# A change to a kernel

A Trainium2 kernel in Tile. Each change is traced through the code before it is run; then its result is given, and at the end why.

## The inputs

From the reference program:

~~~python
D_MODEL = 2048
BATCH = 1
SEQ = 256
DEPTH = 1
N_META = 16
BLOCK = 128
PAD = BLOCK - N_META
MIX_W = D_MODEL
GROUP_W = MIX_W // 4
SSM_W = GROUP_W
SSM_H = 16
SSM_G = SSM_W // SSM_H
SSM_P = 64
ML_HEADS = 4
ML_DH = GROUP_W // ML_HEADS
ML_CONV = 4
FX_HEADS = 4
FX_DH = GROUP_W // FX_HEADS
POOL_WINDOWS = (2, 4, 8, 16)
POOL_GW = GROUP_W // len(POOL_WINDOWS)
D_FF = 4 * D_MODEL
EPS = 1e-6
NEG = -1e30
IN_SPLIT = (SSM_W, GROUP_W, GROUP_W, GROUP_W, GROUP_W, ML_HEADS, ML_HEADS, GROUP_W, GROUP_W, GROUP_W, FX_HEADS, GROUP_W)
IN_COLS = sum(IN_SPLIT)
F32 = jnp.float32
_first_inputs = first_inputs
_narrow_inputs = first_inputs
DEPTH_2 = 2
MLA_HEADS = 8
MLA_NOPE_DIM = 128
MLA_ROPE_DIM = 64
MLA_V_DIM = 128
Q_LORA_RANK = 512
KV_LORA_RANK = 256
MLA_WIDTH = MLA_HEADS * MLA_V_DIM
RET_HEADS = 8
RET_QK_DIM = 128
RET_V_DIM = 128
RET_WIDTH = RET_HEADS * RET_V_DIM
RET_CHUNK = 128
MIX_WIDTH = MLA_WIDTH + RET_WIDTH
D_FF_2 = 4 * D_MODEL
Q_BLOCK = 128
def setup_inputs(seed=0):
    out = dict(first_inputs(seed))
    for name, value in second_inputs(seed + 1).items():
        if name != "x":
            out[name + "_2"] = value
    return out
def setup_inputs(seed=0):
    import zlib
    import numpy as np
    out = dict(_drawn_inputs(seed))
    spreads = {}
    factors = {'attn_norm_2': 8.0,
     'q_norm_2': 8.0,
     'kv_norm_2': 8.0,
     'w_uq_2': 4.157,
     'beta_attn_2': 64.0,
     'beta_ret_2': 8.0,
     'mlp_norm_2': 8.0,
     'final_norm_2': 7.726}
    for name, (base, spread) in spreads.items():
        noise = np.random.default_rng([zlib.crc32(name.encode()), seed]).standard_normal(out[name].shape)
        drawn = base * np.exp(spread * noise) if base else spread * noise
        out[name] = __import__('jax').numpy.asarray(drawn.astype(out[name].dtype))
    for name, factor in factors.items():
        out[name] = (out[name] * factor).astype(out[name].dtype)
    return out
~~~

## The kernel

This version passes the check below. Parts that the changes do not touch are left out, as marked.

~~~python
import math
import numpy as np
import concourse.bacc as bacc
import concourse.bass as bass
import concourse.tile as tile
from concourse import mybir
from concourse.bass_utils import run_bass_kernel_spmd
F32 = mybir.dt.float32
F32R = mybir.dt.float32r
I32 = mybir.dt.int32
AF = mybir.ActivationFunctionType
ALU = mybir.AluOpType
PSUM = bass.MemoryType.PSUM
P = 128
D = 2048
NK = D // P
T = 256
META = 16
L = T + META
# ... lines 20 to 23 left out
RB = ((0, META), (META, META + P), (META + P, L))
VEC = {}
_off = 0
for _n, _w in (
    ("g_pre_mix", 16), ("g_pre_ffn", 16), ("attn_norm0", 16), ("attn_norm1", 16),
# ... lines 29 to 31 left out
    ("lam_re", 16), ("lam_im", 16), ("log_dt", 16), ("gate_b", 1),
):
    VEC[_n] = (_off, _off + _w)
    _off += _w
NVEC = _off
CST = {}
# ... lines 38 to 44 stand in the diff
NCST = _off
class Kern:
    def __init__(self, tc, io):
        self.tc, self.nc, self.io = tc, tc.nc, io
        self.n = 0
    def nm(self, s):
        self.n += 1
        return f"{s}_{self.n}"
    def g(self, w=L, dt=F32):
        return self.gp.tile([P, w], dt, tag="g", name=self.nm("g"))
    def z2(self):
        return self.zp.tile([P, 512], F32, tag="z2", name=self.nm("z"), bufs=3)
    def mixed(self, k):
        self.mix[k] = self.g(T, F32R), self.g(T, F32R)
        return self.mix[k]
# ... lines 60 to 69 stand in the diff
    def cst(self, name, p0=0, p1=P):
        a, b = CST[name]
        return self.csts[p0:p1, a:b]
    def queue(self, aps):
        r = range(len(self.wlist), len(self.wlist) + len(aps))
        self.wlist.extend(aps)
        return list(r)
    def prefetch(self, i):
        nc = self.nc
        while self.wprep < len(self.wlist) and self.wprep <= i:
            j = self.wprep
            with self.tc.high_priority(self.boost):
                raw = self.wp.tile([P, 2048], F32, tag="wraw", name=f"wr{j}", bufs=self.rawbufs)
                nc.sync.dma_start(raw, self.wlist[j])
                hi = self.wp.tile([P, 2048], F32R, tag="whi", name=f"wh{j}", bufs=self.wbufs)
                lo = self.wp.tile([P, 2048], F32R, tag="wlo", name=f"wl{j}", bufs=self.wbufs)
                nc.scalar.copy(hi, raw)
                nc.vector.tensor_tensor(lo, raw, hi.bitcast(F32), op=ALU.subtract)
# ... lines 88 to 92 left out
    def split(self, hi, lo, src, scale=None, scale_is_vec=False):
        nc = self.nc
        if scale is None:
            nc.scalar.copy(hi, src)
            nc.vector.tensor_tensor(lo, src, hi.bitcast(F32), op=ALU.subtract)
        else:
            nc.scalar.activation(hi, src, AF.Copy, scale=scale)
            nc.vector.scalar_tensor_tensor(lo, src, scale, hi.bitcast(F32), op0=ALU.mult, op1=ALU.subtract)
    def dense_t(self, out, w, cols, xh, xl, kts):
        mm = self.nc.tensor.matmul
        hi, lo = w
        for j, k in enumerate(kts):
# ... lines 105 to 108 left out
    def dense_n(self, outs, w, xh, xl, ks, first, last, nt=512, c0=0, cs=512):
        mm = self.nc.tensor.matmul
        hi, lo = w
        for j, k in enumerate(ks):
            c = c0 + j * cs
            for tb, o in enumerate(outs):
# ... lines 115 to 137 left out
    def bcast_cols(self, out, cols):
        nc = self.nc
        pst = self.ps(out.shape[1])
        for col, rows, a, b in cols:
            dg = self.g(P)
            nc.vector.tensor_scalar(dg[:rows, :rows], self.cst("ident", 0, rows)[:, :rows], col, None, op0=ALU.mult)
            nc.tensor.matmul(pst[:, a:b], self.ones[:rows, :P], dg[:rows, :rows], start=True, stop=True)
# ... lines 145 to 151 stand in the diff
        self.vecs = self.cp.tile([P, NVEC], F32, name="vecs")
        self.ones = self.cp.tile([P, P], F32, name="ones")
        self.halfpi = self.cp.tile([P, 1], F32, name="halfpi")
        self.xh = self.xp.tile([P, NK, L], F32R, name="xh")
        self.xl = self.xp.tile([P, NK, L], F32R, name="xl")
        nc.scalar.dma_start(self.vecs, self.io["vecs"])
        nc.vector.memset(self.ones, 1.0)
        nc.vector.memset(self.halfpi, math.pi / 2)
    def xhk(self, a=0, b=L):
# ... lines 161 to 163 left out
    def exp_parts(self, x, n):
        nc = self.nc
        tt, ts, stt = nc.vector.tensor_tensor, nc.vector.tensor_scalar, nc.vector.scalar_tensor_tensor
        xc, k, r, p, s = (self.sp.tile([P, n], F32, tag="exp%d" % i, name=self.nm("e"), bufs=2) for i in range(5))
        ts(xc, x, -87.0, 88.0, op0=ALU.max, op1=ALU.min)
        ts(k, xc, 1.4426950408889634, None, op0=ALU.mult)
        self.round_turns(k, k)
        stt(r, k, -0.693359375, xc, op0=ALU.mult, op1=ALU.add)
        stt(r, k, 2.12194440e-4, r, op0=ALU.mult, op1=ALU.add)
        ts(p, r, 1.0 / 5040, None, op0=ALU.mult)
        for c in (1.0 / 720, 1.0 / 120, 1.0 / 24, 1.0 / 6, 0.5, 1.0):
            stt(p, p, c, r, op0=ALU.add, op1=ALU.mult)
        ts(s.bitcast(I32), k, 127.0, 8388608.0, op0=ALU.add, op1=ALU.mult)
        return p, s
    def mod2pi(self, x, n, w=None):
        nc = self.nc
        c1 = 6.28125
        c2 = float(np.float32(math.floor((2 * math.pi - c1) * 2 ** 21) / 2 ** 21))
        c3 = 2 * math.pi - c1 - c2
        k = self.sp.tile([P, n], F32, tag="mk%d" % n, name=self.nm("k"), bufs=1)
        nc.vector.tensor_scalar(k, x, 1.0 / (2 * math.pi), None, op0=ALU.mult)
        self.round_turns(k, k)
        for c in (c1, c2, c3):
            nc.vector.scalar_tensor_tensor(x, k, -c, x, op0=ALU.mult, op1=ALU.add)
        nc.vector.tensor_scalar(x, x, 3.1415925, -3.1415925, op0=ALU.min, op1=ALU.max)
    def ssm_scalars(self):
        nc = self.nc
        tt, ts, stt = nc.vector.tensor_tensor, nc.vector.tensor_scalar, nc.vector.scalar_tensor_tensor
        sp = self.sp
        def s():
            self.n += 1
            return sp.tile([P, 16], F32, name=self.nm("sc"), tag=self.nm("sc"), bufs=1)
# ... lines 196 to 198 left out
        stt(dt, p, 1.0, e, op0=ALU.add, op1=ALU.mult)
        x = s()
        tt(x, lre, dt, op=ALU.mult)
        p, e = self.exp_parts(x, 16)
        r, em1 = s(), s()
        stt(r, p, 1.0, e, op0=ALU.add, op1=ALU.mult)
        tt(em1, p, e, op=ALU.mult)
        stt(em1, e, -1.0, em1, op0=ALU.add, op1=ALU.add)
        th = s()
        tt(th, lim, dt, op=ALU.mult)
        self.mod2pi(th, 16)
        ab, sn, cs, hs = s(), s(), s(), s()
        nc.scalar.activation(ab, th, AF.Abs)
        nc.scalar.activation(sn, th, AF.Sin)
        nc.scalar.activation(cs, ab, AF.Sin, bias=self.halfpi, scale=-1.0)
        nc.scalar.activation(hs, th, AF.Sin, scale=0.5)
        f, f16, k = s(), s(), s()
        ts(f, th, 1.0 / (2 * math.pi), None, op0=ALU.mult)
        ts(f16, f, 16.0, None, op0=ALU.mult)
        self.round_turns(k, f16)
        tt(f16, f16, k, op=ALU.subtract)
        nre, nim = s(), s()
        tt(nre, em1, cs, op=ALU.mult)
        tt(hs, hs, hs, op=ALU.mult)
        stt(nre, hs, -2.0, nre, op0=ALU.mult, op1=ALU.add)
        tt(nim, r, sn, op=ALU.mult)
        den, a, b = s(), s(), s()
        tt(den, lre, lre, op=ALU.mult)
        tt(a, lim, lim, op=ALU.mult)
        tt(den, den, a, op=ALU.add)
        nc.vector.reciprocal(den, den)
        cre, cim = s(), s()
        tt(a, nre, lre, op=ALU.mult)
        tt(b, nim, lim, op=ALU.mult)
        tt(a, a, b, op=ALU.add)
        tt(cre, a, den, op=ALU.mult)
        tt(a, nim, lre, op=ALU.mult)
        tt(b, nre, lim, op=ALU.mult)
        tt(a, a, b, op=ALU.subtract)
        tt(cim, a, den, op=ALU.mult)
        self.r, self.f, self.f16 = r, f, f16
        ct = self.gp.tile([P, 2, 16, 32], F32, name="ct", tag="b4", bufs=self.b4)
        nc.scalar.dma_start(ct, self.io["ssm_c"])
        self.cpr = self.gp.tile([P, 16, 32], F32, name="cpr", bufs=1)
        self.cpi = self.gp.tile([P, 16, 32], F32, name="cpi", bufs=1)
        tmp = self.gp.tile([P, 16, 32], F32, name="ctmp", tag="b4", bufs=self.b4)
        br = cre[:, :, None].to_broadcast([P, 16, 32])
        bi = cim[:, :, None].to_broadcast([P, 16, 32])
        tt(self.cpr, ct[:, 0], br, op=ALU.mult)
        tt(tmp, ct[:, 1], bi, op=ALU.mult)
        tt(self.cpr, self.cpr, tmp, op=ALU.subtract)
        tt(self.cpi, ct[:, 0], bi, op=ALU.mult)
        tt(tmp, ct[:, 1], br, op=ALU.mult)
# ... lines 252 to 301 stand in the diff
        nc.vector.scalar_tensor_tensor(y, u[:, META:], self.vec("ssm_d", c), yps[:, :T], op0=ALU.mult, op1=ALU.add)
        nc.scalar.activation(q, y, AF.Square)
        nc.vector.tensor_scalar(q, q, 0.044715, 1.0, op0=ALU.mult, op1=ALU.add)
        nc.vector.tensor_tensor(q, q, y, op=ALU.mult)
        nc.scalar.activation(q, q, AF.Tanh, scale=math.sqrt(2 / math.pi))
        nc.vector.scalar_tensor_tensor(y, q, 1.0, y, op0=ALU.add, op1=ALU.mult)
        self.split(yh, yl, y, scale=0.5)
    def glu(self, chunk, half, yh, yl):
        nc = self.nc
        w = self.weight(chunk)
        for j in range(2):
            n = 2 * half + j
# ... lines 314 to 320 stand in the diff
            self.split(*self.mixed(n), v)
    def gates(self, p, rsb):
        nc = self.nc
        tt, ts, stt = nc.vector.tensor_tensor, nc.vector.tensor_scalar, nc.vector.scalar_tensor_tensor
        f, e, cum = self.g(), self.g(), self.g()
        tt(f, p, rsb, op=ALU.mult)
        ts(f, f, self.vec("gate_b"), None, op0=ALU.add)
        nc.scalar.activation(e, f, AF.Abs)
        nc.scalar.activation(e, e, AF.Exp, scale=-1.0)
        nc.scalar.activation(e, e, AF.Ln, bias=1.0)
        stt(e, f, 0.0, e, op0=ALU.min, op1=ALU.subtract)
        nc.vector.tensor_tensor_scan(cum, self.ones[:, 0:1].to_broadcast([P, L]), e, 0.0, op0=ALU.mult, op1=ALU.add)
        cm, at = self.g()[:4], self.g()[:4]
        self.ncf = self.g()[:4]
        self.negm = self.g()[:4]
        nc.scalar.copy(cm, cum[32:36])
        nc.scalar.mul(self.ncf, cum[64:68], -1.0)
        tt(at, f[0:4], cm, op=ALU.subtract)
        nc.vector.tensor_tensor_scan(self.negm, at, at, 0.0, op0=ALU.max, op1=ALU.max)
        ts(self.negm, self.negm, -1.0, None, op0=ALU.mult)
        tt(cm, self.negm, cm, op=ALU.subtract)
        nc.scalar.activation(cm, cm, AF.Exp)
        pa = self.ps(20)
        id4 = self.cst("ident", 0, 4)[:, :4]
        for j, (a, b) in enumerate(RB):
# ... lines 346 to 349 left out
        nc.scalar.copy(self.am[:META, 0], pa[:META, 0:4])
        nc.scalar.copy(self.am[:, 1:3], pa[:, 4:12].rearrange("p (j h) -> p j h", j=2))
        self.expm = self.small([P, 2, 4], tag="gexpm", bufs=1)
        nc.scalar.copy(self.expm, pa[:, 12:20].rearrange("p (j h) -> p j h", j=2))
    def conv_silu(self, raw, tile_i, n0):
        nc = self.nc
        w = L - n0
        c, th = self.g(w), self.g(w)
        nc.scalar.activation(c, raw[:, 3 + n0:3 + L], AF.Copy, scale=self.vec("conv", 4 * tile_i + 3))
# ... lines 359 to 361 left out
        nc.scalar.activation(th, c, AF.Tanh, scale=0.5)
        nc.vector.scalar_tensor_tensor(c, th, 1.0, c, op0=ALU.add, op1=ALU.mult)
        return c
    def v_nat(self, ps, aug):
        nc = self.nc
        vt = self.g()
        nc.scalar.copy(vt, ps)
        pv = self.ps(3 * P)
        for j, (a, b) in enumerate(RB):
            nc.tensor.transpose(pv[:b - a, j * P:j * P + P], vt[:, a:b], self.cst("ident"))
        v = self.gp.tile([P, 3, P + 1], F32, tag="vn", name=self.nm("vn"), bufs=2)
        for j, (a, b) in enumerate(RB):
            n = b - a
            nc.scalar.activation(v[:n, j, :P], pv[:n, j * P:j * P + P], AF.Copy, scale=self.rs1[:n, j:j + 1])
# ... lines 376 to 378 left out
    def mlstm_head(self, h, q, k, v):
        nc = self.nc
        mm, stt = nc.tensor.matmul, nc.vector.scalar_tensor_tensor
        cs = 0.25 * P ** -0.5
        mask = self.cst("mask_st")
        bc = self.ps(T)
        mm(bc, self.cst("sel", 0, 4)[:, h * P:h * P + P], self.negm[:, META:], start=True, stop=True)
        s0 = self.ps(512)
        mm(s0[:META, :T], k[:, 0:META], q, start=True, stop=True)
        mm(s0[:, T:], k[:, META:META + P], q, start=True, stop=True)
        s1 = self.ps(P)
        mm(s1, k[:, META + P:L], q[:, P:], start=True, stop=True)
        ea, eb, ec = self.g(T), self.g(T), self.g(P)
        nc.scalar.activation(ea[:META], bc[:META], AF.Exp, bias=self.am[:META, 0, h:h + 1])
        stt(eb, bc, self.am[:, 1, h:h + 1], mask, op0=ALU.add, op1=ALU.add)
        nc.scalar.activation(eb, eb, AF.Exp)
        stt(ec, bc[:, P:], self.am[:, 2, h:h + 1], mask[:, :P], op0=ALU.add, op1=ALU.add)
        nc.scalar.activation(ec, ec, AF.Exp)
        stt(ea[:META], s0[:META, :T], cs, ea[:META], op0=ALU.mult, op1=ALU.mult)
        stt(eb, s0[:, T:], cs, eb, op0=ALU.mult, op1=ALU.mult)
        stt(ec, s1, cs, ec, op0=ALU.mult, op1=ALU.mult)
        num = self.ps(2 * (P + 1))
        for j in range(2):
            o = num[:, j * (P + 1):(j + 1) * (P + 1)]
            t = slice(j * P, j * P + P)
            mm(o, ea[:META, t], v[:META, 0], start=True, stop=False)
# ... lines 405 to 408 left out
        nc.scalar.copy(ns, num.rearrange("p (j c) -> p j c", j=2))
        for j in range(2):
            junk = self.g(P)
            nc.scalar.activation(junk, ns[:, j, :P], AF.Square, accum_out=self.mlss[:, j, h:h + 1])
            nc.vector.tensor_copy(self.mlden[:, j, h:h + 1], ns[:, j, P:P + 1])
        return ns
    def mlstm_finish(self, nums, so):
        nc = self.nc
        tt, ts = nc.vector.tensor_tensor, nc.vector.tensor_scalar
# ... lines 418 to 421 left out
        tt(r, r, em, op=ALU.max)
        nc.vector.reciprocal(r, r)
        tt(rr, r, r, op=ALU.mult)
        tt(rr, rr, ss, op=ALU.mult)
        y = self.rms(rr, 8, P)
        sc = self.small([P, 8])
        tt(sc, r, y, op=ALU.mult)
        for h in range(4):
            pt = self.ps(T)
            for j in range(2):
                hs = self.g(P)
                ts(hs, nums[h][:, j, :P], sc[:, 4 * j + h:4 * j + h + 1], None, op0=ALU.mult)
                nc.tensor.transpose(pt[:, j * P:j * P + P], hs, self.cst("ident"))
            x = self.g(T)
            nc.vector.scalar_tensor_tensor(x, so[h], 1.0, pt, op0=ALU.add, op1=ALU.mult)
            self.split(*self.mixed(4 + h), x, scale=self.hmlg[:, h:h + 1])
    def softmax_rows(self, s, ns, mask, scale, normalize):
# ... lines 439 to 442 left out
        nc.vector.tensor_scalar(mx, mx, -scale, None, op0=ALU.mult)
        nc.scalar.activation(p, p, AF.Exp, bias=mx, scale=scale, accum_out=sm)
# ... lines 445 to 448 left out
    def fox_head(self, h, q, k, v):
        nc = self.nc
        mm = nc.tensor.matmul
        id_ = self.cst("ident")
        ps = []
        for j in range(2):
            ns = META + P * (j + 1)
            s = self.ps(ns)
            mm(s, self.cst("sel", 0, 4)[:, h * P:h * P + P], self.ncf[:, :ns], start=True, stop=False)
            mm(s, q[:, j * P:j * P + P], k[:, :ns], start=False, stop=True)
            p, _ = self.softmax_rows(s, ns, self.cst("mask_ts")[:, L - ns:], 1.0, True)
            ps.append(p)
        t0, t1 = self.ps(512), self.ps(P)
        for j in range(2):
            nc.tensor.transpose(t0[:META, j * P:j * P + P], ps[j][:, 0:META], id_)
            nc.tensor.transpose(t0[:, T + j * P:T + j * P + P], ps[j][:, META:META + P], id_)
        nc.tensor.transpose(t1, ps[1][:, META + P:], id_)
        pa, pb, pc = self.g(T), self.g(T), self.g(P)
        nc.scalar.copy(pa[:META], t0[:META, :T])
        nc.vector.tensor_copy(pb, t0[:, T:])
        nc.scalar.copy(pc, t1)
        o = self.ps(T)
        mm(o, v[:META, 0, :P], pa[:META], start=True, stop=False)
        mm(o, v[:, 1, :P], pb, start=False, stop=False)
        mm(o[:, P:], v[:, 2, :P], pc, start=False, stop=True)
        self.split(*self.mixed(8 + h), o)
    def pool(self, i, u, pw):
        nc = self.nc
        w = 2 << i
# ... lines 478 to 488 stand in the diff
        self.split(*self.mixed(12 + i), p, scale=self.vec("pool_scale", i))
    def block1_mix(self):
        nc, io = self.nc, self.io
        tt, stt = nc.vector.tensor_tensor, nc.vector.scalar_tensor_tensor
        self.mix = [None] * NK
        order = PROJ1[:4] + ["gate"] + PROJ1[4:]
        wi = {n: io["w_in"][i] for i, n in enumerate(PROJ1 + ["gate"])}
        chunk = dict(zip(order[:33], self.queue([wi[n] for n in order[:33]])))
        glu_c = self.queue([io["glu_w"][i] for i in range(2)])
        chunk.update(zip(order[33:], self.queue([wi[n] for n in order[33:]])))
        wo_c = self.queue([io["w_out"][cg, kg] for cg in range(4) for kg in self.wo_order])
        xts = []
        def load_x(c):
            xt = self.gp.tile([P, 2, L], F32, tag="b4", name=self.nm("xt"), bufs=self.b4)
            nc.sync.dma_start(xt, io["x_t"][:, 2 * c:2 * c + 2])
            xts.append(xt)
# ... lines 505 to 507 left out
            load_x(c)
        self.prefetch(1)
        for c in range(8):
            if c >= 4:
                load_x(c)
            for k in range(2):
# ... lines 514 to 520 stand in the diff
        for z in range(2):
            c = slice(1024 * z, 1024 * z + 1024)
            xt = self.gp.tile([P, 1024], F32, tag="b4", name=self.nm("xn"), bufs=self.b4)
            nc.scalar.dma_start(xt[:META], io["meta"][:, c])
# ... lines 525 to 531 stand in the diff
        self.rs1 = self.small([P, 3], tag="rs1", bufs=1)
        nc.vector.tensor_copy(self.rs1, rs)
        rsb = self.gp.tile([P, L], F32, name="rsb", bufs=1)
        self.bcast_cols(rsb, [(self.rs1[:b - a, j:j + 1], b - a, a, b) for j, (a, b) in enumerate(RB)])
        self.hglub = self.small([P, 8], tag="hglub", bufs=1)
        nc.vector.tensor_scalar(self.hglub, self.vec("glu_b", 0, 8), 0.5, None, op0=ALU.mult)
        self.hmlg = self.small([P, 4], tag="hmlg", bufs=1)
        nc.vector.tensor_scalar(self.hmlg, self.vec("ml_g", 0, 4), 0.5, None, op0=ALU.mult)
        self.mlss = self.small([P, 2, 4], tag="mlss", bufs=1)
        self.mlden = self.small([P, 2, 4], tag="mlden", bufs=1)
        def proj(name, a=0):
            p = self.dps()[:, :L - a]
            w = self.weight(chunk[name])
# ... lines 545 to 574 stand in the diff
            q = self.conv_silu(evac(f"mq{h}", pad=3), h, META)
            k = self.conv_silu(evac(f"mk{h}", pad=3), 4 + h, 0)
            v = self.v_nat(proj(f"mv{h}"), True)
            o = evac(f"mo{h}", META)
            nc.scalar.activation(o, o, AF.Tanh, scale=0.5)
            so.append(o)
            nums.append(self.mlstm_head(h, q, k, v))
            ssm_group(h)
        self.mlstm_finish(nums, so)
        for h in range(4):
            q = evac(f"fq{h}", META, scale=P ** -0.5)
            k = evac(f"fk{h}")
            v = self.v_nat(proj(f"fv{h}"), False)
            self.fox_head(h, q, k, v)
# ... lines 589 to 598 stand in the diff
        return lambda k: m[k][0], lambda k: m[k][1]
    def to_x(self, cg, gain):
        nc = self.nc
        for k in range(4 * cg, 4 * cg + 4):
            pt = self.ps(T)
            for tb in range(2):
                nc.tensor.transpose(pt[:, tb * P:tb * P + P], self.X[:, tb, k * P:k * P + P], self.cst("ident"))
            self.split(self.xh[:, k, :T], self.xl[:, k, :T], pt, scale=self.vec(gain, k))
    def x_ssq(self, cg, ssq):
        nc = self.nc
        for tb in range(2):
            nc.scalar.activation(self.z2(), self.X[:, tb, 512 * cg:512 * cg + 512], AF.Square,
                                 accum_out=ssq[:, tb, cg:cg + 1])
    def rms_parts(self, ssq):
        s = self.small([P, 2])
        self.nc.vector.tensor_reduce(s, ssq, axis=mybir.AxisListType.X, op=ALU.add)
# ... lines 615 to 617 left out
    def post_norm(self, y, ssq_y, gain):
# ... lines 619 to 621 left out
        for cg in range(4):
            c = slice(512 * cg, 512 * cg + 512)
            for tb in range(2):
                x = self.X[:, tb, c]
# ... lines 626 to 629 left out
    def take(self, cg, src, y, ssq, gi):
        nc = self.nc
        gb = self.z2()
        nc.scalar.dma_start(gb, self.io["g_post"][:, gi, 512 * cg:512 * cg + 512])
        for tb in range(2):
            nc.scalar.activation(self.z2(), src[tb], AF.Square, accum_out=ssq[:, tb, cg:cg + 1])
            nc.vector.tensor_tensor(y(tb, cg), src[tb], gb, op=ALU.mult)
    def ffn(self, up, down, rs, done):
        nc = self.nc
        xh, xl = self.xhk(0, T)
        hht = self.yp.tile([P, NK, T], F32R, name=self.nm("hh"), tag="hh", bufs=1)
        hlt = self.yp.tile([P, NK, T], F32R, name=self.nm("hl"), tag="hl", bufs=1)
        hh, hl = (lambda k: hht[:, k]), (lambda k: hlt[:, k])
        for qt in range(4):
            for c in range(4):
# ... lines 645 to 648 left out
                us = []
                for tb in range(2):
                    u = self.yp.tile([P, 512], F32, tag="u", name=self.nm("u"), bufs=4)
                    nc.vector.tensor_scalar(u, outs[tb], 0.0, rs[:, tb:tb + 1], op0=ALU.max, op1=ALU.mult)
                    nc.scalar.activation(u, u, AF.Square)
                    us.append(u)
                for k in range(4):
                    pt = self.ps(T)
                    for tb in range(2):
                        nc.tensor.transpose(pt[:, tb * P:tb * P + P], us[tb][:, k * P:k * P + P], self.cst("ident"))
# ... lines 659 to 671 left out
    def out_dense(self, chunks, order, cg, xh, xl):
        outs = [self.dps(), self.dps()]
        for j, kg in enumerate(order):
# ... lines 675 to 677 left out
    def block1_out(self, wo_c):
        yt = [self.gp.tile([P, 2, 512], F32, tag="b4", name=self.nm("y"), bufs=self.b4) for _ in range(4)]
        y = lambda tb, cg: yt[cg][:, tb]
        ssq = self.new_ssq()
        hh, hl = self.mixk()
        for cg in range(4):
            self.take(cg, self.out_dense(wo_c, self.wo_order, cg, hh, hl), y, ssq, 0)
        return self.post_norm(y, ssq, "g_pre_ffn")
    def block1_ffn(self, rs):
        nc, io = self.nc, self.io
        up, down = self.queue_ffn(io["mlp_w1"], io["mlp_w2"])
        yt = self.yp.tile([P, 2, D], F32, name="y", tag="y", bufs=1)
        y = lambda tb, cg: yt[:, tb, 512 * cg:512 * cg + 512]
        ssq = self.new_ssq()
        def done(cg, qt, outs):
            for tb in range(2):
                if qt == 0:
                    nc.scalar.copy(y(tb, cg), outs[tb])
                else:
                    nc.vector.tensor_tensor(y(tb, cg), outs[tb], y(tb, cg), op=ALU.add)
            if qt == 3:
                self.take(cg, [y(tb, cg) for tb in range(2)], y, ssq, 1)
        self.ffn(up, down, rs, done)
        return self.post_norm(y, ssq, "attn_norm0")
    def rope_tables(self):
        nc = self.nc
        pos_i = self.yp.tile([P, T], I32, name="posi", tag="u", bufs=4)
        pos = self.yp.tile([P, T], F32, name="posf", tag="u", bufs=4)
        nc.scalar.dma_start(pos_i, self.io["positions"])
        nc.vector.tensor_copy(pos, pos_i)
        self.rope = {}
        for dim in (128, 64):
            a = self.yp.tile([P, T], F32, name=f"ang{dim}", tag="u", bufs=4)
            b = self.yp.tile([P, T], F32, name=f"anb{dim}", tag="u", bufs=4)
            cs = self.rp.tile([P, T], F32, name=f"cos{dim}")
            sn = self.rp.tile([P, T], F32, name=f"sin{dim}")
            nc.vector.tensor_scalar(a, pos, self.cst(f"inv{dim}"), None, op0=ALU.mult)
            self.mod2pi(a, T)
            nc.scalar.activation(b, a, AF.Abs)
            nc.scalar.activation(sn, a, AF.Sin)
            nc.scalar.activation(cs, b, AF.Sin, bias=self.halfpi, scale=-1.0)
            self.rope[dim] = (cs, sn)
    def rotate(self, a, b, cs, sn, oa=None, ob=None):
        tt = self.nc.vector.tensor_tensor
        t1, t2 = self.g(T), self.g(T)
        oa = self.g(T) if oa is None else oa
        ob = self.g(T) if ob is None else ob
        tt(oa, a, cs, op=ALU.mult)
        tt(t1, b, sn, op=ALU.mult)
        tt(ob, b, cs, op=ALU.mult)
        tt(t2, a, sn, op=ALU.mult)
        tt(oa, oa, t1, op=ALU.subtract)
        tt(ob, ob, t2, op=ALU.add)
# ... lines 731 to 749 left out
        tt = nc.vector.tensor_tensor
        tt(v, pn, rs, op=ALU.mult)
        tt(v, v, rs, op=ALU.mult)
        y = self.rms(v, 2, n * P)
        rt = self.small([P, 2])
        tt(rt, y, rs, op=ALU.mult)
# ... lines 756 to 758 left out
    def attn_layer(self, l, rs):
        nc, io = self.nc, self.io
        tt, ts, stt, mm = nc.vector.tensor_tensor, nc.vector.tensor_scalar, nc.vector.scalar_tensor_tensor, nc.tensor.matmul
        gp = self.gp
# ... lines 763 to 783 left out
        def b4():
            return gp.tile([P, 2, 512], F32, tag="b4", name=self.nm("b4"), bufs=self.b4)
        rsb = self.g(T)
# ... lines 787 to 801 left out
        p1, p2 = self.ps(T), self.ps(T)
        ksel = self.cst("ksel")
# ... lines 804 to 827 left out
        scale = 192 ** -0.5
# ... lines 829 to 897 left out
        def ret_head(h, vr, on, mv):
# ... lines 899 to 907 left out
            pt = gp.tile([P, 384], F32, tag="pt", name=self.nm("pt"), bufs=3)
            tt(pt, s, dec, op=ALU.mult)
            o = self.ps(T)
            hv = slice(P * (h % 4), P * (h % 4) + P)
# ... lines 912 to 914 left out
            for tb in range(2):
# ... lines 916 to 919 left out
                nc.scalar.copy(on[:, tb, hv], ob)
        for c in range(2):
            vr = b4()
# ... lines 923 to 925 left out
            for tb in range(2):
                nc.scalar.activation(vr[:, tb], outs[tb], AF.Copy, scale=rs[:, tb:tb + 1])
            if c == 0:
                mla_out()
            on = b4()
# ... lines 931 to 934 left out
            ts(var, mv[:, :, 1], EPS, None, op0=ALU.add)
            rstd = self.rsqrt(var, 8)
            sg = b4()
# ... lines 938 to 940 left out
            for tb in range(2):
                z = self.z2()
                nc.scalar.activation(z, outs[tb], AF.Copy, scale=rs[:, tb:tb + 1])
                nc.scalar.activation(sg[:, tb], z, AF.Tanh, scale=0.5)
                stt(sg[:, tb], sg[:, tb], 1.0, z, op0=ALU.add, op1=ALU.mult)
            for j in range(4):
                hv = slice(P * j, P * j + P)
                for tb in range(2):
                    i = 2 * j + tb
                    ts(on[:, tb, hv], on[:, tb, hv], mv[:, i, 0:1], rstd[:, i:i + 1], op0=ALU.subtract, op1=ALU.mult)
            for j in range(4):
                hv = slice(P * j, P * j + P)
                h = 4 * c + j
                pt = self.ps(T)
# ... lines 955 to 957 left out
                self.split(*self.mixed(8 + h), pt, scale=hb[:, h:h + 1])
        return cwo
    def x_add(self, cg, outs):
        for tb in range(2):
            x = self.X[:, tb, 512 * cg:512 * cg + 512]
            self.nc.vector.tensor_tensor(x, outs[tb], x, op=ALU.add)
    def attn_out(self, l, cwo):
        hh, hl = self.mixk()
        ssq = self.new_ssq()
        for cg in range(4):
            self.x_add(cg, self.out_dense(cwo, self.o_order, cg, hh, hl))
            self.to_x(cg, f"mlp_norm{l}")
            self.x_ssq(cg, ssq)
        return self.rms_parts(ssq)
    def layer_ffn(self, l, rs, next_gain):
        up, down = self.queue_ffn(self.io["w_up"][l], self.io["w_down"][l])
        ssq = self.new_ssq()
        def done(cg, qt, outs):
            self.x_add(cg, outs)
            if qt == 3:
                if next_gain:
                    self.to_x(cg, next_gain)
                self.x_ssq(cg, ssq)
        self.ffn(up, down, rs, done)
        return self.rms_parts(ssq)
    def run(self):
# ... lines 984 to 1013 stand in the diff
                for cg in range(4):
                    for tb in range(2):
                        c = slice(512 * cg, 512 * cg + 512)
                        o = fp.tile([P, 512], F32, tag="o", name=self.nm("o"), bufs=4)
                        nc.vector.scalar_tensor_tensor(o, self.X[:, tb, c], self.rsk[:, tb:tb + 1], gf[:, c],
# ... lines 1019 to 1025 stand in the diff
    PROJ1 += [f"{_n}{_h}" for _n in ("mq", "mk", "mv", "mo")]
for _h in range(4):
    PROJ1 += [f"{_n}{_h}" for _n in ("fq", "fk", "fv")]
PROJ1 += ["pu%d" % i for i in range(4)]
def cols_t(v):
    return np.asarray(v).reshape(-1, P).T
# ... lines 1032 to 1037 left out
def constants():
    c = np.zeros((P, NCST), np.float32)
    def put(name, v):
        a, b = CST[name]
        c[:v.shape[0], a:b] = v
    i = np.arange(P)
    put("ident", np.eye(P))
    put("tri", (i[:, None] <= i[None, :]).astype(np.float32))
    put("mask_st", np.concatenate([np.where(i[:, None] <= i[None, :], 0.0, NEG), np.zeros((P, P))], 1))
    put("mask_ts", np.concatenate([np.zeros((P, L - P)), np.where(i[None, :] <= i[:, None], 0.0, NEG)], 1))
    sel = np.zeros((4, 4, P))
# ... lines 1049 to 1057 stand in the diff
    ks = np.zeros((P, 2, P))
    for z in range(2):
        for m in range(P):
            ks[32 * z + m % 32, z, m] = 1.0
    put("ksel", ks.reshape(P, 2 * P))
    return c
def decay_table():
    d = np.zeros((P, 8, 384), np.float64)
    i = np.arange(P)
# ... lines 1067 to 1074 left out
def prepare(inp):
# ... lines 1076 to 1079 left out
    a["x_t"] = h.reshape(L, NK, P).transpose(2, 1, 0)
    a["x_n"] = x.reshape(2, P, D).transpose(1, 0, 2)
    a["meta"] = meta
    vecs = np.zeros((P, NVEC), np.float32)
    def put(name, v):
        s, e = VEC[name]
        vecs[:, s:e] = v
    put("g_pre_mix", cols_t(f["g_pre_mix"][0]))
    put("g_pre_ffn", cols_t(f["g_pre_ffn"][0]))
    for l in range(2):
        put(f"attn_norm{l}", cols_t(f["attn_norm_2"][l]))
        put(f"mlp_norm{l}", cols_t(f["mlp_norm_2"][l]))
        put(f"beta_attn{l}", cols_t(f["beta_attn_2"][l]))
        put(f"beta_ret{l}", cols_t(f["beta_ret_2"][l]))
        put(f"q_norm{l}", cols_t(f["q_norm_2"][l]))
        put(f"kv_norm{l}", cols_t(f["kv_norm_2"][l]))
    put("conv", f["ml_conv_w"][0].reshape(4, 8, P).transpose(2, 1, 0).reshape(P, 32))
    put("ml_g", cols_t(f["ml_norm_g"][0]))
    put("pool_scale", cols_t(f["pool_scale"][0]))
    put("ssm_d", cols_t(f["ssm_d"][0].reshape(-1)))
    put("glu_b", cols_t(f["ssm_glu_b"][0]))
    put("lam_re", cols_t(f["ssm_lam_re"][0].reshape(-1)))
    put("lam_im", cols_t(f["ssm_lam_im"][0].reshape(-1)))
    put("log_dt", cols_t(np.repeat(f["ssm_log_dt"][0], 64)))
    gb = np.zeros((P, 1), np.float32)
    gb[0:4, 0], gb[32:36, 0], gb[64:68, 0] = f["ml_gate_bias"][0][:4], f["ml_gate_bias"][0][4:], f["fx_gate_bias"][0]
    put("gate_b", gb)
# ... lines 1107 to 1111 left out
    names = ("su", "mq", "mk", "mv", "mo", "mi", "mf", "fq", "fk", "fv", "ff", "pu")
    offs = dict(zip(names, np.cumsum((0,) + sizes)))
    cols = np.concatenate([np.arange(P) + offs[n[:2]] + P * int(n[2:]) for n in PROJ1])
# ... lines 1115 to 1120 left out
    for z, (bn, cn) in enumerate((("ssm_b_re", "ssm_c_re"), ("ssm_b_im", "ssm_c_im"))):
# ... lines 1122 to 1134 left out
    a["g_post"] = np.broadcast_to(np.stack([f["g_post_mix"][0], f["g_post_ffn"][0]]), (P, 2, D))
    a["positions"] = np.broadcast_to(f["positions_2"].reshape(1, T), (P, T)).astype(np.int32, copy=False)
# ... lines 1137 to 1174 left out
def build(nc, arrays):
    io = {}
    for name, v in arrays.items():
        io[name] = nc.dram_tensor(f"in_{name}", v.shape, mybir.dt.from_np(v.dtype), kind="ExternalInput").ap()
    io["out"] = nc.dram_tensor("out", (T, D), F32, kind="ExternalOutput").ap()
# ... lines 1180 to 1187 left out
~~~

## The check

Each version is built for the chip and then run in the instruction-level simulator with its race detector on. The run must end, and the outputs must be finite and agree with the reference within bounds. A version can fail by a data race, a semaphore race, a deadlock, NaN or inf, wrong values, a read of memory that it has not written, or a refusal by the build. The simulator fills memory that was never written with NaN and refuses most reads of bytes that still belong to an earlier tile. Tile gives a tile its slot at its first write; tiles of one tag take their slots in the order in which the code first writes them, while other ready work may be reordered; a deadlock over slots is found when the kernel is built.

## Change 1, to the kernel above

~~~diff
--- before.py
+++ after.py
@@ -38,7 +38,7 @@
 _off = 0
 for _n, _w in (
     ("ident", 128), ("tri", 128), ("mask_st", 256), ("mask_ts", 272), ("sel", 512),
-    ("t1", 272), ("t0", 272), ("inv128", 1), ("inv64", 1), ("ksel", 256),
+    ("t1", 256), ("t0", 256), ("tm", 16), ("inv128", 1), ("inv64", 1), ("ksel", 256),
 ):
     CST[_n] = (_off, _off + _w)
     _off += _w
@@ -60,10 +60,10 @@
     def small(self, shape, dt=F32, tag=None, bufs=None):
         return self.sp.tile(shape, dt, tag=tag or "s%d" % int(np.prod(shape[1:])), name=self.nm("s"), bufs=bufs)
     def ps(self, w=512, parts=P):
-        t = self.pp.tile([P, 512], F32, tag="m", name=self.nm("pm"), bufs=4)
+        t = self.pp.tile([P, 512], F32, tag="m", name=self.nm("pm"), bufs=self.banks[1])
         return t[:parts, :w]
     def dps(self):
-        return self.pp.tile([P, 512], F32, tag="d", name=self.nm("pd"), bufs=4)
+        return self.pp.tile([P, 512], F32, tag="d", name=self.nm("pd"), bufs=self.banks[0])
     def vec(self, name, i=0, n=1):
         a, b = VEC[name]
         return self.vecs[:, a + i:a + i + n]
@@ -145,7 +145,7 @@
         nc.scalar.copy(out, pst)
     def setup(self, ctx_pools):
         nc = self.nc
-        self.cp, self.wp, self.xp, self.pp, self.sp = ctx_pools
+        self.cp, self.wp, self.xp, self.sp = ctx_pools
         self.wlist, self.wprep, self.wt = [], 0, {}
         self.look, self.rawbufs, self.wbufs = 2, 3, 2
         self.csts = self.cp.tile([P, NCST], F32, name="csts")
@@ -252,50 +252,77 @@
         stt(self.cpi, self.cpi, -1.0, tmp, op0=ALU.mult, op1=ALU.subtract)
         self.bre = self.gp.tile([P, 2, 4, P], F32, name="bbd", tag="b4", bufs=self.b4)
         nc.scalar.dma_start(self.bre, self.io["ssm_b"])
-    def ssm_table(self, i):
-        nc = self.nc
-        a, b, c = self.g(), self.g(), self.g()
-        ts, stt, tt = nc.vector.tensor_scalar, nc.vector.scalar_tensor_tensor, nc.vector.tensor_tensor
-        ts(a, self.cst("t1"), self.f16[:, i:i + 1], None, op0=ALU.mult)
-        stt(a, self.cst("t0"), self.f[:, i:i + 1], a, op0=ALU.mult, op1=ALU.add)
+    def turns_sin(self, a, b, cos, sin, nsin=None):
+        nc = self.nc
         self.round_turns(b, a)
-        tt(a, a, b, op=ALU.subtract)
+        nc.vector.tensor_tensor(a, a, b, op=ALU.subtract)
+        nc.scalar.activation(sin, a, AF.Sin, scale=6.283185)
+        if nsin is not None:
+            nc.scalar.activation(nsin, a, AF.Sin, scale=-6.283185)
         nc.scalar.activation(b, a, AF.Abs)
-        nc.scalar.activation(c, a, AF.Sin, scale=6.283185)
-        nc.scalar.activation(a, b, AF.Sin, bias=self.halfpi, scale=-6.283185)
-        return a, c
-    def ssm_state(self, i, u, yps, tab):
+        nc.scalar.activation(cos, b, AF.Sin, bias=self.halfpi, scale=-6.283185)
+    def s1(self, w=T):
+        return self.gp.tile([P, w], F32, tag="s1", name=self.nm("s1"), bufs=6)
+    def ssm_meta(self, us):
         nc = self.nc
         tt = nc.vector.tensor_tensor
-        cs, sn = tab
+        sh = [P, 16, META]
+        v3 = lambda t: t.rearrange("p (i t) -> p i t", i=16)
+        a, b, cs, sn = self.s1(), self.s1(), self.s1(), self.s1()
+        tt(v3(a), self.f[:, :, None].to_broadcast(sh), self.cst("tm")[:, None, :].to_broadcast(sh), op=ALU.mult)
+        self.turns_sin(a, b, cs, sn)
+        ub = self.gp.tile([P, 4, 4, META], F32, name="ub", bufs=1)
+        nc.vector.memset(ub, 0.0)
+        bm = self.pp.tile([P, 2, T], F32, tag="b", name="bm", bufs=1)
+        for c in range(4):
+            for j in range(4):
+                rows = slice(32 * j, 32 * j + 32)
+                nc.scalar.copy(ub[rows, c, j], us[c][rows, :META])
+            for z in range(2):
+                nc.tensor.matmul(bm[:, z, 64 * c:64 * c + 64], self.bre[:, z, c],
+                                 ub[:, c].rearrange("p j t -> p (j t)"), start=True, stop=True)
+        x, y, zr, zi = self.s1(), self.s1(), a, b
+        tt(x, bm[:, 0], cs, op=ALU.mult)
+        tt(y, bm[:, 1], sn, op=ALU.mult)
+        tt(zr, x, y, op=ALU.add)
+        tt(x, bm[:, 1], cs, op=ALU.mult)
+        tt(y, bm[:, 0], sn, op=ALU.mult)
+        tt(zi, x, y, op=ALU.subtract)
+        rm = cs
+        nc.vector.tensor_copy(v3(rm), self.r[:, :, None].to_broadcast(sh))
+        nc.vector.memset(v3(rm)[:, :, 0:1], 0.0)
+        self.q0 = self.gp.tile([P, 2, T], F32, name="q0", bufs=1)
+        for z, v in enumerate((zr, zi)):
+            nc.vector.tensor_tensor_scan(self.q0[:, z], rm, v, 0.0, op0=ALU.mult, op1=ALU.add)
+    def ssm_state(self, i, u, yps):
+        nc = self.nc
+        tt = nc.vector.tensor_tensor
+        scr = self.X.rearrange("p a (s z t) -> p (a s) z t", z=2, t=T)
+        k = i % 2
+        A, B, C, sn = (scr[:, 4 * k + n] for n in range(4))
+        a, b, cs = self.s1(), self.s1(), self.s1()
+        nc.scalar.activation(b, self.cst("t1"), AF.Copy, scale=self.f16[:, i:i + 1])
+        nc.vector.scalar_tensor_tensor(a, self.cst("t0"), self.f[:, i:i + 1], b, op0=ALU.mult, op1=ALU.add)
+        self.turns_sin(a, b, cs, sn[:, 0], sn[:, 1])
+        cb = cs[:, None, :].to_broadcast([P, 2, T])
         j, c = i % 4, i // 4
         rows = slice(32 * j, 32 * j + 32)
-        bu = []
+        bu = self.pp.tile([P, 2, T], F32, tag="b", name=self.nm("bu"), bufs=1)
         for z in range(2):
-            p = self.ps(L)
-            nc.tensor.matmul(p, self.bre[rows, z, c], u[rows], start=True, stop=True)
-            bu.append(p)
-        a, b, zr, zi = self.g(), self.g(), self.g(), self.g()
-        tt(a, bu[0], cs, op=ALU.mult)
-        tt(b, bu[1], sn, op=ALU.mult)
-        tt(zr, a, b, op=ALU.add)
-        c2, d = self.g(), self.g()
-        tt(c2, bu[1], cs, op=ALU.mult)
-        tt(d, bu[0], sn, op=ALU.mult)
-        tt(zi, c2, d, op=ALU.subtract)
-        rb = self.r[:, i:i + 1].to_broadcast([P, L])
-        nc.vector.tensor_tensor_scan(a, rb, zr, 0.0, op0=ALU.mult, op1=ALU.add)
-        nc.vector.tensor_tensor_scan(b, rb, zi, 0.0, op0=ALU.mult, op1=ALU.add)
-        R = slice(META, L)
-        tt(zr[:, R], a[:, R], cs[:, R], op=ALU.mult)
-        tt(c2[:, R], b[:, R], sn[:, R], op=ALU.mult)
-        tt(zr[:, R], zr[:, R], c2[:, R], op=ALU.subtract)
-        tt(zi[:, R], a[:, R], sn[:, R], op=ALU.mult)
-        tt(d[:, R], b[:, R], cs[:, R], op=ALU.mult)
-        tt(zi[:, R], zi[:, R], d[:, R], op=ALU.add)
+            nc.tensor.matmul(bu[:, z], self.bre[rows, z, c], u[rows, META:], start=True, stop=True)
+        tt(A, bu, cb, op=ALU.mult)
+        tt(B, bu[:, ::-1], sn, op=ALU.mult)
+        tt(A, A, B, op=ALU.add)
+        rb = self.r[:, i:i + 1].to_broadcast([P, T])
+        for z in range(2):
+            q0 = self.q0[:, z, META * i + META - 1:META * i + META]
+            nc.vector.tensor_tensor_scan(B[:, z], rb, A[:, z], q0, op0=ALU.mult, op1=ALU.add)
+        tt(A, B, cb, op=ALU.mult)
+        tt(C, B[:, ::-1], sn, op=ALU.mult)
+        tt(A, A, C, op=ALU.subtract)
         o = yps[rows, :T]
-        nc.tensor.matmul(o, self.cpr[:, i], zr[:, R], start=True, stop=False)
-        nc.tensor.matmul(o, self.cpi[:, i], zi[:, R], start=False, stop=True)
+        nc.tensor.matmul(o, self.cpr[:, i], A[:, 0], start=True, stop=False)
+        nc.tensor.matmul(o, self.cpi[:, i], A[:, 1], start=False, stop=True)
     def ssm_out(self, c, u, yps, yh, yl):
         nc = self.nc
         y, q = self.g(T), self.g(T)
@@ -314,7 +341,7 @@
             pv, pg = self.dps()[:, :T], self.dps()[:, :T]
             self.dense_t(pv, w, lambda k: (2 * j * 4 + k) * P, lambda k: yh[k], lambda k: yl[k], range(4))
             self.dense_t(pg, w, lambda k: ((2 * j + 1) * 4 + k) * P, lambda k: yh[k], lambda k: yl[k], range(4))
-            v, t = self.g(T), self.g(T)
+            v, t = self.s1(), self.s1()
             nc.scalar.activation(v, pv, AF.Identity, bias=self.hglub[:, n:n + 1], scale=0.5)
             nc.scalar.activation(t, pg, AF.Tanh, bias=self.hglub[:, 4 + n:5 + n], scale=0.5)
             nc.vector.scalar_tensor_tensor(v, t, 1.0, v, op0=ALU.add, op1=ALU.mult)
@@ -478,11 +505,11 @@
         s, off = u, 0
         st = 1
         while st < w:
-            nx = self.g()
+            nx = self.s1(L)
             lo = META - (w - 1) + (2 * st - 1)
             nc.vector.tensor_tensor(nx[:, lo:], s[:, lo:], s[:, lo - st:L - st], op=ALU.add)
             s, st = nx, 2 * st
-        d = self.g(T)
+        d = self.s1()
         nc.vector.scalar_tensor_tensor(d, s[:, META:], 1.0 / w, u[:, META:], op0=ALU.mult, op1=ALU.subtract)
         p = self.ps(T)
         nc.tensor.matmul(p, pw[:, i], d, start=True, stop=True)
@@ -514,7 +541,6 @@
                 kk = 2 * c + k
                 self.split(self.xh[:, kk], self.xl[:, kk], xts[c][:, k], scale=self.vec("g_pre_mix", kk))
         self.prefetch(2)
-        nc.scalar.dma_start(self.X, io["x_n"])
         nc.scalar.dma_start(self.csts, io["csts"])
         ss2 = self.small([P, 3, 2], tag="ss2", bufs=1)
         nc.vector.memset(ss2, 1.0)
@@ -525,7 +551,8 @@
             nc.scalar.activation(xt[:META], xt[:META], AF.Square, accum_out=ss2[:META, 0, z:z + 1])
             for j in range(2):
                 xt = self.gp.tile([P, 1024], F32, tag="b4", name=self.nm("xn"), bufs=self.b4)
-                nc.scalar.activation(xt, self.X[:, j, c], AF.Square, accum_out=ss2[:, j + 1, z:z + 1])
+                nc.scalar.dma_start(xt, io["x_n"][:, j, c])
+                nc.scalar.activation(xt, xt, AF.Square, accum_out=ss2[:, j + 1, z:z + 1])
         ss = self.small([P, 3], tag="ss1", bufs=1)
         tt(ss, ss2[:, :, 0], ss2[:, :, 1], op=ALU.add)
         rs = self.rms(ss, 3, D)
@@ -545,30 +572,31 @@
             xh, xl = self.xhk(a)
             self.dense_t(p, w, lambda k: k * P, xh, xl, range(NK))
             return p
-        def evac(name, a=0, pad=0, scale=None):
+        def evac(name, a=0, pad=0, scale=None, s1=False):
             p = proj(name, a)
             if pad:
                 t = self.gp.tile([P, 3 + L], F32, tag="cv", name=self.nm("cv"), bufs=3)
                 nc.vector.memset(t[:, 0:3], 0.0)
                 o = t[:, 3:]
             else:
-                t = o = self.g(L - a)
-            if scale:
-                stt(o, p, scale, rsb[:, a:], op0=ALU.mult, op1=ALU.mult)
-            else:
-                tt(o, p, rsb[:, a:], op=ALU.mult)
+                t = o = self.s1(L) if s1 else self.g(L - a)
+            with self.tc.high_priority(self.boost):
+                if scale:
+                    stt(o, p, scale, rsb[:, a:], op0=ALU.mult, op1=ALU.mult)
+                else:
+                    tt(o, p, rsb[:, a:], op=ALU.mult)
             return t
         self.ssm_scalars()
         us = []
         for c in range(4):
             us.append(evac("su%d" % c))
+        self.ssm_meta(us)
         self.gates(proj("gate"), rsb)
         yh, yl = ([self.g(T, F32R) for c in range(4)] for z in range(2))
         def ssm_group(c):
-            yps = self.pp.tile([P, 512], F32, tag="m", name=self.nm("yps"), bufs=4)
-            tabs = [self.ssm_table(4 * c + j) for j in range(4)]
+            yps = self.pp.tile([P, 512], F32, tag="y", name=self.nm("yps"), bufs=1)
             for j in range(4):
-                self.ssm_state(4 * c + j, us[c], yps, tabs[j])
+                self.ssm_state(4 * c + j, us[c], yps)
             self.ssm_out(c, us[c], yps, yh[c], yl[c])
         nums, so = [], []
         for h in range(4):
@@ -589,10 +617,11 @@
         pwt = self.z2()
         pw = pwt.rearrange("p (i d) -> p i d", i=4)
         nc.scalar.dma_start(pwt, io["pool_w"])
+        nc.sync.dma_start(self.X, io["x_n"])
         for half in range(2):
             self.glu(glu_c[half], half, yh, yl)
         for i in range(4):
-            self.pool(i, evac("pu%d" % i), pw)
+            self.pool(i, evac("pu%d" % i, s1=True), pw)
         return wo_c
     def mixk(self):
         m = list(self.mix)
@@ -984,30 +1013,35 @@
         tc, nc, io = self.tc, self.nc, self.io
         self.wo_order = (1, 2, 0, 3)
         self.o_order = (0, 1, 2, 3)
+        psum = lambda n: tc.tile_pool(name=n, bufs=1, space=PSUM, reuse_waits="tile")
         with tc.tile_pool(name="cp", bufs=1) as cp, tc.tile_pool(name="wp", bufs=1) as wp, \
                 tc.tile_pool(name="xp", bufs=1) as xp, tc.tile_pool(name="sp", bufs=4) as sp, \
-                tc.tile_pool(name="rp", bufs=1) as rp, tc.tile_pool(name="pp", bufs=1, space=PSUM) as pp:
-            self.setup((cp, wp, xp, pp, sp))
+                tc.tile_pool(name="rp", bufs=1) as rp:
+            self.setup((cp, wp, xp, sp))
             self.rp = rp
             self.X = rp.tile([P, 2, D], F32, name="X")
             self.rsk = rp.tile([P, 2], F32, name="rsk")
             with tc.tile_pool(name="g1", bufs=self.g1bufs, reuse_waits="tile") as gp:
                 self.gp = self.zp = gp
-                self.b4 = 5
-                wo_c = self.block1_mix()
-                nc.vector.tensor_copy(self.rsk, self.block1_out(wo_c))
-            with tc.tile_pool(name="y1", bufs=1, reuse_waits="tile") as yp:
-                self.yp = self.zp = yp
-                self.rope_tables()
-                nc.vector.tensor_copy(self.rsk, self.block1_ffn(self.rsk))
-            for l in range(2):
-                with tc.tile_pool(name=f"g2{l}", bufs=self.g2bufs, reuse_waits="tile") as gp:
-                    self.gp = self.zp = gp
-                    self.b4 = 6
-                    nc.vector.tensor_copy(self.rsk, self.attn_out(l, self.attn_layer(l, self.rsk)))
-                with tc.tile_pool(name=f"y2{l}", bufs=1, reuse_waits="tile") as yp:
+                self.b4 = 4
+                self.banks = (3, 3)
+                with psum("p1") as self.pp:
+                    wo_c = self.block1_mix()
+                    nc.vector.tensor_copy(self.rsk, self.block1_out(wo_c))
+            self.banks = (4, 4)
+            with psum("p2") as self.pp:
+                with tc.tile_pool(name="y1", bufs=1, reuse_waits="tile") as yp:
                     self.yp = self.zp = yp
-                    nc.vector.tensor_copy(self.rsk, self.layer_ffn(l, self.rsk, "attn_norm1" if l == 0 else None))
+                    self.rope_tables()
+                    nc.vector.tensor_copy(self.rsk, self.block1_ffn(self.rsk))
+                for l in range(2):
+                    with tc.tile_pool(name=f"g2{l}", bufs=self.g2bufs, reuse_waits="tile") as gp:
+                        self.gp = self.zp = gp
+                        self.b4 = 6
+                        nc.vector.tensor_copy(self.rsk, self.attn_out(l, self.attn_layer(l, self.rsk)))
+                    with tc.tile_pool(name=f"y2{l}", bufs=1, reuse_waits="tile") as yp:
+                        self.yp = self.zp = yp
+                        nc.vector.tensor_copy(self.rsk, self.layer_ffn(l, self.rsk, "attn_norm1" if l == 0 else None))
             with tc.tile_pool(name="fin", bufs=1, reuse_waits="tile") as fp:
                 gf = fp.tile([P, D], F32, name="gf")
                 nc.scalar.dma_start(gf, io["g_final"])
@@ -1019,7 +1053,7 @@
                                                        op0=ALU.mult, op1=ALU.mult)
                         nc.sync.dma_start(io["out"][tb * P:tb * P + P, c], o)
     boost = 3000
-    g1bufs = 38
+    g1bufs = 34
     g2bufs = 41
 PROJ1 = ["su%d" % i for i in range(4)]
 for _h in range(4):
@@ -1049,9 +1083,10 @@
     for h in range(4):
         sel[h, h] = 1.0
     put("sel", sel.reshape(4, 512))
-    t = np.arange(L)
-    put("t1", np.broadcast_to(t // 16, (P, L)))
-    put("t0", np.broadcast_to(t % 16, (P, L)))
+    t = np.arange(T)
+    put("t1", np.broadcast_to(t // 16, (P, T)))
+    put("t0", np.broadcast_to(t % 16, (P, T)))
+    put("tm", np.broadcast_to(np.arange(META) - META, (P, META)))
     for dim in (128, 64):
         inv = np.power(np.float32(10000.0), -np.arange(0, dim, 2, dtype=np.float32) / np.float32(dim))
         put(f"inv{dim}", np.tile(inv, 256 // dim)[:, None])
~~~

### Trace

1. Hunks in order.
 - CST: `t1`/`t0` shrink to 256 columns, `tm` (16) is new.
 - `ps`/`dps`: buffer counts come from `self.banks`.
 - `setup`: `pp` leaves the tuple.
 - `ssm_table` is replaced by `turns_sin`, `s1` (new tag, 6 buffers) and `ssm_meta` (`ub`, `bm`, `q0`).
 - `ssm_state`: scratch moves into `self.X`; PSUM tag "b" has 1 buffer.
 - `glu`, `pool`: temporaries move to "s1".
 - `block1_mix`: the early load of X goes; `x_n` slices go through b4 tiles; `evac` gains boosted priority and `s1`; `yps` takes tag "y"; X loads late on the sync queue.
 - `run`: PSUM pools p1 and p2; b4 goes 5 to 4, g1bufs 38 to 34.
 - `constants`: fills `t1`, `t0`, `tm`.

2. Constants. `put("tm", ...)` writes 16 columns with values -16..-1 on 128 rows; `t1`, `t0` are 256 wide, as the slots are. The csts DMA precedes `ssm_scalars` in code, and `ssm_meta` follows. Every byte read has a writer.

3. PSUM banks. p1: d 3 + m 3 + b 1 + y 1 = 8 banks. p2: 4 + 4 = 8. p1 closes before p2 opens, and `self.pp` is bound before `block1_mix`. `setup` as printed uses no PSUM.

4. Can three "m" banks starve? `mlstm_head` first-writes bc, s0, s1, num. bc is finished by the `ec` addition, which needs only bc, so num gets its bank. `fox_head` has two score tiles, then t0, t1, o; each score tile is released once its softmax has read it. Three suffice. For "d", `out_dense` needs two: tiles 0,1, then 2 and 0 again, and slot 0 frees after `take`, which needs no later matmul. "y" with one buffer waits for the `ssm_out` read of the previous group.

5. Row tiles in one bank. For j=0, `bu` comes from rows 0..31, for j=1 from rows 32..63, both into the single "b" bank. The Trainium skill's PSUM page warns that TensorE writes from different row tiles into one bank collide if concurrent. Between them stand `tt(A, bu, cb...)` and `tt(B, bu[:, ::-1]...)`: the next tile cannot take the slot until those VectorE reads finish, and they follow the matmuls. Within one `bu` both z use the same rows. `bm` uses all rows and is likewise read by VectorE before reuse. No overlap remains.

6. Accumulation bits. `bm` gets eight matmuls into disjoint columns (64c..64c+63, each z), each start and stop in one. The PSUM page says clearing touches bits, not data, so earlier columns survive. `yps` keeps a start/stop pair per 32-row quadrant, groups in sequence.

7. Meta values. `ub` is zeroed, then `us[c][rows, :META]` fills block j only on its rows. Contraction over 128 rows with `bre[:, z, c]` therefore equals the 32-row product. Column 64c+16j+t = 16i+t for i=4c+j, matching `v3`. For i=0 columns 0..15, i=7 columns 112..127, i=15 columns 240..255. `rm` holds r with zero at t=0 of each segment, so the one scan restarts 16 times. `q0` is read at column 16i+15: 15, 127, 255. All written.

8. Does the phase agree across the split? Meta uses times -16..-1, the main part 0..255, so the rotated state continues directly and `q0` is the right initial. `sn[:,0]` is sin, `sn[:,1]` is -sin. Forward: A0 = bu0·cos + bu1·sin, A1 = bu1·cos − bu0·sin, the removed formulas. Backward: A−C gives B0·cos − B1·sin and B1·cos + B0·sin, again equal. Sin arguments stay within 6.283185·0.5, and the cosine argument within ±π/2. Values hold.

9. Aliasing in `ssm_meta`. a, b, cs, sn, x, y are exactly six s1 slots. zr=a and zi=b are written after the last trig reads; rm=cs after the products. The six suffice.

10. X as scratch. The rearrangement yields 8 slots of [2,256], 8·512=4096 = 2·D. k=0 uses 0..3, k=1 uses 4..7. sn, A, B, C are each wholly written before a read. State i+2 overwrites what state i read; those are accesses of one tile, which Tile orders. The late `dma_start(self.X, io["x_n"])` follows every `ssm_group` in code, so it waits for their readers, including the matmuls on A. The first printed later reader of X is in `post_norm`. It loads 2·D per partition, all of X.

11. Operands. `bu[:, ::-1]` is a step of −256 on a free dimension, partitions still in dim 0; the Trainium skill's SBUF page confines only dim 0. Each VectorE instruction has one PSUM input at most. `ub` copies start at 0, 32, 64, 96 on both sides. The scan initial is a [P,1] fp32 pointer. Whether the slicing accepts a negative step is builder behaviour not printed.

12. Slots of "g" at 34. At `glu`: mix 4..11 hold 16, yh/yl 8, mix 0..3 another 8: 32. Then yh/yl release and pool adds 8: 32. Fox, last head: 8+8+6 held, ncf 1, and q, k, vt, two probabilities, pa, pb, pc: 31. That assumes probabilities live in g; either way it fits. MLSTM head 3: about 12 held, the `ns` tiles aside, plus 11 temporaries. Pool i=3: u, four sums, d = six s1 slots exactly, with no later tile needed.

13. b4 at 4. Loads are released in order; ct, ctmp, bre hold three; `block1_out` needs four after bre is done. Where `ns` of `mlstm_head` lives is in the left-out lines; if it were b4, four plus bre would exceed four. Not established.

14. Space in g1: −4·1088 −4096 + 6·1088 + 1024 + 2048 = +1152, csts −64: +1088 bytes net per partition. Left-out allocations in `sp` and the pool prevent a total; a tight fit is possible.

15. Boosted `evac`. Priority changes order only among ready work; tag order stays in code order. The X DMA can hold later weight loads on sync, but an issue order consistent with dependencies forms no cycle.

16. Weighing: no printed line gives a fault. The riskiest access is the single `bu` bank shared by different row tiles, closed by the VectorE reads that precede slot release. Residual doubt lies in the small space growth, the unseen `ns` tag and the reversed slice. The forecast is a pass.

Verdict before the run: it passes the check (chance of passing: 72 in 100).

### Result

The version passed the check.

## Why change 1 passed

A near version deadlocked:

~~~text
DeadlockException: Deadlock detected!
Tile g_489_3670 (needed by I-3671, InstTensorTensor from kernel.py::510) is waiting for a slot of tag 'g' of pool 'g1' (bufs=31); all of that tag's slots are held by g_314_2312, g_315_2313, g_320_2325, g_321_2326, g_326_2338, g_327_2339, g_332_2351, g_333_2352, g_358_2575, g_359_2576, g_384_2799, g_385_2800, g_410_3023, g_411_3024, g_436_3247, g_437_3248, g_443_3291, g_444_3292, g_449_3326, g_450_3327, g_455_3367, g_456_3368, g_461_3402, g_462_3403, g_468_3469, g_469_3470, g_476_3538, g_477_3539, g_485_3609, g_486_3610, g_488_3668.
[cut]
~~~

From that version to this one (the hunks that bear on the fault; 2 others are left out):

~~~diff
--- before.py
+++ after.py
@@ -262,6 +262,6 @@
         nc.scalar.activation(b, a, AF.Abs)
         nc.scalar.activation(cos, b, AF.Sin, bias=self.halfpi, scale=-6.283185)
-    def s1(self):
-        return self.gp.tile([P, T], F32, tag="s1", name=self.nm("s1"), bufs=6)
+    def s1(self, w=T):
+        return self.gp.tile([P, w], F32, tag="s1", name=self.nm("s1"), bufs=6)
     def ssm_meta(self, us):
         nc = self.nc
@@ -506,9 +506,9 @@
         st = 1
         while st < w:
-            nx = self.g()
+            nx = self.s1(L)
             lo = META - (w - 1) + (2 * st - 1)
             nc.vector.tensor_tensor(nx[:, lo:], s[:, lo:], s[:, lo - st:L - st], op=ALU.add)
             s, st = nx, 2 * st
-        d = self.g(T)
+        d = self.s1()
         nc.vector.scalar_tensor_tensor(d, s[:, META:], 1.0 / w, u[:, META:], op0=ALU.mult, op1=ALU.subtract)
         p = self.ps(T)
@@ -573,5 +573,5 @@
             self.dense_t(p, w, lambda k: k * P, xh, xl, range(NK))
             return p
-        def evac(name, a=0, pad=0, scale=None):
+        def evac(name, a=0, pad=0, scale=None, s1=False):
             p = proj(name, a)
             if pad:
@@ -580,5 +580,5 @@
                 o = t[:, 3:]
             else:
-                t = o = self.g(L - a)
+                t = o = self.s1(L) if s1 else self.g(L - a)
             with self.tc.high_priority(self.boost):
                 if scale:
@@ -622,5 +622,5 @@
             self.glu(glu_c[half], half, yh, yl)
         for i in range(4):
-            self.pool(i, evac("pu%d" % i), pw)
+            self.pool(i, evac("pu%d" % i, s1=True), pw)
         return wo_c
     def mixk(self):
@@ -1054,5 +1054,5 @@
                         nc.sync.dma_start(io["out"][tb * P:tb * P + P, c], o)
     boost = 3000
-    g1bufs = 31
+    g1bufs = 34
     g2bufs = 41
 PROJ1 = ["su%d" % i for i in range(4)]
~~~

The tight place is tag "g". Each `mixed` call takes two tiles, and each of the four column groups of `block1_out` reads all 16 pairs through `mixk`, the last group only after all 16 pairs exist. So 32 "g" slots stay held at the end of `block1_mix`. `g1bufs = 34` covers that with two spare. `nx = self.s1(L)`, `d = self.s1()` and `evac("pu%d" % i, s1=True)` keep the pool's input, sums and difference out of "g". The last window writes u, four sums and d, six "s1" tiles of which at most three are live at once, so the six slots suffice.

The near message shows the opposite. Its 31 holders, read from name spacing, are 8 tiles of `mlstm_finish`, 8 of `fox_head`, 8 of `glu`, 6 from three pools, and g_488, the fourth pool's u. g_489, the `TensorTensor` output, is the first sum and finds no slot. u is freed only once that pool's d is written, and the 30 mix tiles wait for the output projection, which needs the fourth pool. With 31 slots even the mix alone, 32, could not fit. Raising to 34 with the old temporaries in "g" would peak at 33 by count (not run), so the count is the deciding line and the "s1" moves add margin. Against the kernel before change 1, `self.b4 = 4` frees 4096 bytes; against the near version, the three extra slots and wider "s1" cost 3264 + 384.

Rule: a slot is freed only after its tile's last use, from the code and the message.

On a chip. No chip run of this version is shown, and a pass in the simulator leaves that open.

The trace in hindsight. Step 12 decided it: pool total 32 against 34, and six "s1" slots. One count there is false: "mix 4..11 hold 16, yh/yl 8, mix 0..3 another 8: 32". The last `glu` pair is written after `pg`'s final matmuls, the last readers of yh/yl, so at most 16 + 8 + 6 = 30 coexist with them. Its "six s1 slots exactly" for the last pool is also too high: each sum is freed once the next sum, or d, has read it, so u and two more tiles are the most alive at once. Both errors are on the safe side. Steps 4 and 12 rested on left-out `softmax_rows` lines; step 13 left the tag of `ns` open. The pass settles that no "b4" shortage arises, that the space in step 14 fits, and that `bu[:, ::-1]` builds. The byte sum of 1152 and the bank counts recount correctly.

To carry over. When a change lowers a tag's buffer count, count first the tiles that must all live until one late consumer, then add that stage's temporaries. Moving temporaries to another tag needs the same count there.
